# A change to a kernel

A Trainium2 kernel in raw Bass. Each change is traced through the code before it is run; then its result is given, and at the end why.

## The inputs

From the reference program:

~~~python
D_MODEL = 2048
BATCH = 1
SEQ = 256
DEPTH = 2
CHUNK = 64
N_META = 16
N_MIXERS = 2
N_S5_LAYERS = (DEPTH + 1) // 2
N_ATT_LAYERS = DEPTH // 2
EPS = 1e-6
S5_WIDTH = D_MODEL // 2
S5_GROUP = 16
S5_GROUPS = S5_WIDTH // S5_GROUP
S5_STATE = 64
DT_MIN = 1e-3
DT_MAX = 1e-1
HEAD_DIM = 64
N_HEADS = D_MODEL // HEAD_DIM
N_KV = N_HEADS // 8
GQA = N_HEADS // N_KV
Q_WIDTH = N_HEADS * HEAD_DIM
KV_WIDTH = N_KV * HEAD_DIM
WINDOW = 128
WINDOW_CHUNKS = WINDOW // CHUNK
REL_BUCKETS = 32
REL_MAX_DIST = 128
D_FF = 4 * D_MODEL
kernel_name = "hybrid_s5_swa_sink_streaming_trunk"
~~~

The reference program's inputs, by name, type and shape:

~~~text
x: float32 [1, 256, 2048]
meta_tokens: float32 [16, 2048]
norm_mix_gain: float32 [2, 2048]
norm_mlp_gain: float32 [2, 2048]
s5_w_in: float32 [1, 2048, 1024]
s5_log_dt: float32 [1, 64]
s5_a_re: float32 [1, 64, 64]
s5_a_im: float32 [1, 64, 64]
s5_b_re: float32 [1, 64, 64, 16]
s5_b_im: float32 [1, 64, 64, 16]
s5_c_re: float32 [1, 64, 16, 64]
s5_c_im: float32 [1, 64, 16, 64]
s5_d: float32 [1, 1024]
s5_w_glu: float32 [1, 1024, 1024]
s5_b_glu: float32 [1, 1024]
s5_w_out: float32 [1, 1024, 2048]
attn_w_qkv: float32 [1, 2048, 2560]
attn_q_gain: float32 [1, 64]
attn_k_gain: float32 [1, 64]
attn_sinks: float32 [1, 32]
attn_w_o: float32 [1, 2048, 2048]
rel_bias_table: float32 [32, 32]
mlp_w1: float32 [2, 2048, 8192]
mlp_w2: float32 [2, 8192, 2048]
~~~

## The kernel

This version passes the check below. Parts that the changes do not touch are left out, as marked.

~~~python
import math
from contextlib import ExitStack
import numpy as np
import concourse.bass as bass
from concourse import mybir
F32, F32R, I32 = mybir.dt.float32, mybir.dt.float32r, mybir.dt.int32
ACT, ALU, AX = mybir.ActivationFunctionType, mybir.AluOpType, mybir.AxisListType
D, NMETA, SEQ = 2048, 16, 256
L = NMETA + SEQ
KT = D // 128
DFF = 4 * D
EPS = 1e-6
# ... lines 13 to 15 left out
CHUNKS = L // 2
HD, NH, NKV = 64, 32, 4
CHUNK, NC = 64, SEQ // 64
HEADS = NH // NKV
KEYS = 2 * CHUNK + NMETA
RING = 4
QKVW = D + 2 * NKV * HD
H_IN, H_GLU, H_OUT, H_MLP0 = 0, 16, 24, 40
H_QKV = H_MLP0 + 256
H_WO = H_QKV + 40
H_MLP1 = H_WO + 32
# ... lines 27 to 33 stand in the diff
V_GAIN, V_D, V_BGLU, V_QG, V_KG, NVEC = 0, 64, 72, 80, 81, 82
REL0 = L - 1
NREL = REL0 + CHUNK
NEG = -1.0e30
# ... lines 38 to 55 left out
def trunk(nc, x, meta, g_mix, g_mlp, w_in, log_dt, a_re, a_im, b_re, b_im, c_re, c_im, d_skip,
# ... lines 57 to 60 left out
    def sem(name):
        if name not in sems:
            sems[name] = ctx.enter_context(nc.semaphore(name))
        return sems[name]
    def sb(name, shape, dt=F32):
        return ctx.enter_context(nc.sbuf_tensor(name, shape, dt))
    def at(offset, name, shape, dt=F32):
        with ExitStack() as st:
            if offset:
                st.enter_context(nc.sbuf_tensor(f"below_{name}", [128, offset // 4], F32))
            return st.enter_context(nc.sbuf_tensor(name, shape, dt))
    def view(ap, dims):
        return bass.AP(ap.tensor, ap.offset, [list(ap.ap[0])] + [list(d) for d in dims])
    with ctx:
# ... lines 75 to 79 left out
        vecs = sb("vecs", [128, NVEC])
        hbglu = sb("hbglu", [128, 8])
        sinkb = sb("sinkb", [128, NH])
        var = sb("var", [128, L])
        rs0 = sb("rs0", [128, L])
        rstd = sb("rstd", [128, L])
        acc = ctx.enter_context(nc.psum_tensor("acc", [128, 8, 512], F32))
        ident, ones, block64 = cst[:, 0, :], cst[:, 1, :], cst[:, 2, :]
        mask2, mask32 = cst[:, 3, :], cst[:, 4, :]
        steps, mask8 = cst[:, 5, 0:25], cst[:, 5, 32:40]
        HG, A0, AR = 0, 34816, 52224
        hg_hi = at(HG, "hg_hi", [128, KT, L], F32R)
        hg_lo = at(HG + 17408, "hg_lo", [128, KT, L], F32R)
# ... lines 93 to 126 left out
        yb = at(AR + 33792 + 13056, "yb", [128, 2, L])
        tb = at(AR + 33792 + 15232, "tb", [128, L])
        ghb = at(AR + 50176 + 4352, "ghb", [128, 2, L])
        thb = at(AR + 50176 + 6528, "thb", [128, L])
# ... lines 131 to 151 stand in the diff
        vw = at(A0, "vw", [128, NC, NKV, HD])
        vm = at(A0 + 4096, "vm", [128, NKV, HEADS, HD])
        kvb = at(A0 + 12288, "kvb", [128, 4, L])
        o_hi = at(HG, "o_hi", [128, KT, SEQ], F32R)
        o_lo = at(HG + 17408, "o_lo", [128, KT, SEQ], F32R)
# ... lines 157 to 159 left out
        ob = at(AR + 17408, "ob", [128, 8, 512])
        bias_dram = nc.dram_tensor("bias_by_distance", (NH, NREL), F32, kind="Internal").ap()
        s_raw = [sem(f"raw_landed{k}") for k in range(RING)]
# ... lines 163 to 165 left out
        def load_half(sp, h0, i, src):
            if h0 >= RING:
                sp.wait_ge(sem("lo_split"), half(h0 - RING + 1, i))
            sp.dma_start(raw[:, h0 % RING, :, :], src).then_inc(s_raw[h0 % RING], 16)
        def split_hi(act, h0, i=None):
            k = h0 % RING
            n = 16 * (h0 // RING + 1)
            act.wait_ge(s_raw[k], n if i is None else n + 16 * (32 // RING) * i)
            if h0 >= RING:
                act.wait_ge(sem("half_used"), half(h0 - RING + 1, i))
            nc.scalar.activation(whi[:, k, :, :], raw[:, k, :, :], ACT.Copy).then_inc(sem("hi_split"), 1)
        def split_lo(dve, h0, i=None):
            k = h0 % RING
# ... lines 179 to 194 stand in the diff
            if g0 >= 2:
                pe.wait_ge(sem("group_out"), g0 - 1 if gi is None else g0 - 1 + 6 * gi)
            for j in range(halves):
                if ready:
                    ready(j)
                mm_half(pe, h0 + j, i, g0 % 2, xh, xl, 2 * j, cols, j == 0, j == halves - 1)
        def norm_act(act, k, g, cols, written):
            act.wait_ge(*written)
            for t in range(4 * g, 4 * g + 4):
                last = nc.scalar.activation(gained[k][0][:, t, cols], h[:, t, cols], ACT.Copy,
                                            scale=vecs[:, V_GAIN + 16 * k + t:V_GAIN + 16 * k + t + 1])
            last.then_inc(sem("hg_hi_ready"), 1)
            if 4 * k + g > 0:
                act.wait_ge(sem("ssq_ready"), 4 * k + g)
            nc.scalar.activation(sqb[:, :, cols], h[:, 4 * g:4 * g + 4, cols],
                                 ACT.Square).then_inc(sem("sq_ready"), 1)
        def norm_dve(dve, k, g, cols):
            dve.wait_ge(sem("hg_hi_ready"), 4 * k + g + 1)
            for t in range(4 * g, 4 * g + 4):
                last = nc.vector.scalar_tensor_tensor(
# ... lines 215 to 217 left out
            last.then_inc(sem("hg_ready"), 1)
            dve.wait_ge(sem("sq_ready"), 4 * k + g + 1)
            nc.vector.tensor_reduce(out=ssq[:, g, cols], in_=sqb[:, :, cols].rearrange("p t n -> p n t"),
                                    axis=AX.X, op=ALU.add).then_inc(sem("ssq_ready"), 1)
        def norm_pe(pe, k, bank, cols):
            n = cols.stop - cols.start
            for g in range(4):
                pe.wait_ge(sem("ssq_ready"), 4 * k + g + 1)
                m = nc.tensor.matmul(acc[:, bank, 0:n], ones, ssq[:, g, cols], start=g == 0, stop=g == 3)
            m.then_inc(sem("stat_ready"), 1)
        chain = [0]
        def link(ins):
            chain[0] += 1
            ins.then_inc(sem("dve_chain"), 1)
            nc.vector.wait_ge(sem("dve_chain"), chain[0])
        def newton(y, v, t):
            link(nc.vector.scalar_tensor_tensor(out=t, in0=v, scalar=-0.5, in1=y, op0=ALU.mult, op1=ALU.mult))
            link(nc.vector.tensor_tensor(t, t, y, ALU.mult))
            link(nc.vector.scalar_tensor_tensor(out=y, in0=t, scalar=1.5, in1=y, op0=ALU.add, op1=ALU.mult))
# ... lines 237 to 241 left out
                                    ALU.add).then_inc(sem("var_ready"), 1)
# ... lines 243 to 245 left out
        def norm_rstd_act(act, k, cols):
            act.wait_ge(sem("var_ready"), k + 1)
            nc.scalar.activation(rs0[:, cols], var[:, cols], ACT.Ln).then_inc(sem("ln_ready"), 1)
            act.wait_ge(sem("ln_ready"), k + 1)
            nc.scalar.activation(rs0[:, cols], rs0[:, cols], ACT.Exp, scale=-0.5).then_inc(sem("rs0_ready"), 1)
        STAT_BANK = [7, 4 * ((G_MLP0 + 1) % 2), 4 * ((G_QKV + 1) % 2), 4 * ((G_MLP1 + 1) % 2)]
# ... lines 252 to 258 left out
                def ready(j):
                    if i is None and c == 0 and g == 0 and j % 2 == 0:
                        pe.wait_ge(sem("hg_ready"), 4 * k + j // 2 + 1)
                if i is None and c == 0 and g == 1:
                    pe.wait_ge(sem("group_out"), g0)
                    norm_pe(pe, k, STAT_BANK[k], cols)
                    pe.wait_ge(sem("var_ready"), k + 1)
                mm_group(pe, h0 + 8 * g, i, g0 + g, i, *gained[k], 8, cols, ready)
            for g in range(4):
                def ready(j):
                    if g == 0 and j % 2 == 0:
                        pe.wait_ge(sem("a_ready"), c_val(16 * layer + j // 2 + 1, 2))
# ... lines 271 to 286 left out
                    dve.wait_ge(sem("half_used"), half(h0 + j + 1, i))
# ... lines 288 to 294 left out
                            op0=ALU.max, op1=ALU.mult).then_inc(sem("group_out"), 1)
                    else:
                        g = ends - 2
                        dve.wait_ge(sem("group_out"), g0 + ends - 5 if i is None else g0 + ends - 5 + 6 * i)
                        dst = h[:, 4 * g:4 * g + 4, cols]
                        nc.vector.tensor_tensor(dst, dst, src, ALU.add).then_inc(sem("group_out"), 1)
# ... lines 301 to 317 left out
                    act.wait_ge(sem("group_out"), g0 + ends + 1 if i is None else g0 + ends + 1 + 6 * i)
# ... lines 319 to 325 left out
                    norm_act(act, 2, ends - 2, ALLT, (sem("group_out"), g0 + ends + 1))
# ... lines 327 to 376 left out
                    sp.wait_ge(sem("ob_act" if tb == 0 else "ob_dve"), g + 1)
# ... lines 378 to 381 left out
        def _(pe):
# ... lines 383 to 421 left out
                    pe.wait_ge(sem("hg_ready"), j // 2 + 1)
# ... lines 423 to 430 left out
            pe.wait_ge(sem("var_ready"), 1)
# ... lines 432 to 435 left out
                    pe.wait_ge(sem("group_out"), k // 2 + 1)
# ... lines 437 to 448 left out
            def s5_in(i):
# ... lines 450 to 454 left out
                for part in range(2):
                    for r in range(2):
                        for a in range(4):
                            rows = slice(32 * a, 32 * a + 32)
                            m = nc.tensor.matmul(acc[:, a, CHUNKS * part:CHUNKS * (part + 1)],
                                                 wb[rows, i, 1 - r, part, :], u[rows, i, r::2],
                                                 start=part == 0 and r == 0, stop=r == 1,
                                                 skip_group_check=True)
# ... lines 463 to 488 left out
            for g in range(2):
                if g == 1:
                    pe.wait_ge(sem("y_read"), CT)
                def ready(j):
                    if g == 0:
                        pe.wait_ge(sem("g_ready"), 2 * j + 2)
                mm_group(pe, H_GLU + 4 * g, None, G_GLU + g, None, g_hi, g_lo, 4, ALLT, ready)
            for g in range(4):
                def ready(j):
                    if g == 0 and j % 2 == 0:
                        pe.wait_ge(sem("z_ready"), j // 2 + 1)
                mm_group(pe, H_OUT + 4 * g, None, G_OUT + g, None, a_hi, a_lo, 4, ALLT, ready)
            mlp_pe(pe, H_MLP0, G_MLP0, 0, 0, None, ALLT)
            with pe.Fori(1, 7) as c:
                mlp_pe(pe, H_MLP0, G_MLP0, 0, None, c, ALLT)
            mlp_pe(pe, H_MLP0, G_MLP0, 0, 7, None, ALLT)
            def kv_stats():
                pe.wait_ge(sem("group_out"), G_QKV + 1)
# ... lines 507 to 577 stand in the diff
                        o = acc[rows, 7, :].rearrange("p (t c q) -> p t c q", t=4, c=2)[:, :, cp, :]
                        nc.tensor.matmul(o, vw[:, 2 * pr + cp, n, :],
                                         ptw[:, par::2, CHUNK * cp:CHUNK * cp + CHUNK],
                                         start=cp == 0, stop=False, skip_group_check=True)
                    for t in range(4):
# ... lines 583 to 601 stand in the diff
            mlp_pe(pe, H_MLP1, G_MLP1, 1, 7, None, REAL)
            for g in range(4):
                if g % 2 == 0:
# ... lines 605 to 611 stand in the diff
        def _(act):
            act.dma_start(tbl[:, :], rel_table).then_inc(sem("bias_in_landed"), 16)
            act.dma_start(oh[:, :], onehot).then_inc(sem("bias_in_landed"), 16)
            act.dma_start(cst[:, :, :], consts.rearrange("p (a b) -> p a b", a=6)).then_inc(sem("cst_landed"), 16)
            rows = [(16 * k, (g_mix, g_mlp)[k % 2][k // 2].rearrange("(a b) -> a b", b=128)) for k in range(4)]
# ... lines 617 to 632 left out
            act.dma_start(sinkb[:, :], bass.AP(sinks.tensor, sinks.offset, [[0, 128], [1, NH]])).then_inc(sem("sink_landed"), 16)
            act.wait_ge(sem("start_out"), 1)
            act.dma_start(bias_dram, biast[:, :]).then_inc(sem("bias_stored"), 16)
            for g in range(4):
                norm_act(act, 0, g, ALLT, (sem("x_out"), g + 1))
# ... lines 638 to 664 left out
            for j in range(8):
                split_hi(act, H_GLU + j + RING)
                if j % 4 == 3:
                    g = j // 4
                    act.wait_ge(sem("half_used"), H_GLU + j + 1)
                    if g:
                        act.wait_ge(sem("z_ready"), g)
                    for n in range(4):
                        last = nc.scalar.activation(rbuf[:, n, :], acc[:, 4 * ((G_GLU + g) % 2) + n, 0:L], ACT.Tanh,
                                                    scale=0.5, bias=hbglu[:, 4 * g + n:4 * g + n + 1])
                    last.then_inc(sem("glu_tanh"), 1)
                    act.wait_ge(sem("group_out"), G_GLU + g + 1)
                    nc.scalar.activation(a_hi[:, 4 * g:4 * g + 4, :], rbuf[:, :, :], ACT.Copy,
                                         scale=0.5).then_inc(sem("z_hi_ready"), 1)
            for j in range(16):
                split_hi(act, H_OUT + j + RING)
                if j % 4 == 3:
                    norm_act(act, 1, j // 4, ALLT, (sem("group_out"), G_OUT + j // 4 + 1))
            act.wait_ge(sem("bias_stored"), 16)
            bd = bias_dram
            for par in range(2):
                act.dma_start(bias_w[64 * par:64 * par + 64, :, :],
                              bass.AP(bd.tensor, REL0 - 2 * CHUNK + 1, [[1, 64], [NREL, NH], [1, 128]])).then_inc(sem("bias_landed"), 16)
            for pr in range(2):
                for par in range(2):
                    first = REL0 - NMETA - CHUNK * (2 * pr + par + 1) + 1
                    act.dma_start(bias_m[64 * par:64 * par + 64, pr, :, :],
                                  bass.AP(bd.tensor, first, [[1, 64], [NREL, NH], [1, NMETA]])).then_inc(sem("bias_landed"), 16)
# ... lines 693 to 696 left out
            def inverse_root(v, y, ready, n, done):
                act.wait_ge(sem(ready), n)
                nc.scalar.activation(y, v, ACT.Ln).then_inc(sem(done + "_ln"), 1)
                act.wait_ge(sem(done + "_ln"), n)
# ... lines 701 to 721 stand in the diff
                act.wait_ge(sem("max_ready"), s + 1)
                if s >= 2:
                    act.wait_ge(sem("p_ready"), s - 1)
                for hh in range(HEADS):
# ... lines 726 to 748 stand in the diff
            with act.Fori(1, 7) as c:
                mlp_act(act, H_MLP1, G_MLP1, 1, None, c, REAL, False)
# ... lines 751 to 757 stand in the diff
            def plink(ins):
                pchain[0] += 1
                ins.then_inc(sem("pool_chain"), 1)
                pool.wait_ge(sem("pool_chain"), pchain[0])
# ... lines 762 to 810 left out
            for s in range(8):
                b = 6 * (s % 2)
                pool.wait_ge(sem("rden_ready"), s + 1)
                if s:
                    pool.wait_ge(sem("t_ready"), s)
# ... lines 816 to 820 left out
        def _(dve):
            v = nc.vector
            tt, ts, stt = v.tensor_tensor, v.tensor_scalar, v.scalar_tensor_tensor
            dve.wait_ge(sem("par_landed"), 48)
            v.tensor_copy(prow[:, 2, :].rearrange("q (g p) -> q g p", g=2),
                          view(dtrow[:, :], [[1, 2], [0, STATE]])).then_inc(sem("dt_spread"), 1)
            dve.wait_ge(sem("start_tr"), 1)
            v.tensor_copy(biast[:, :], acc[0:NH, 7, 0:NREL]).then_inc(sem("start_out"), 1)
            dve.wait_ge(sem("start_tr"), 2)
            v.tensor_copy(vecs[:, :], acc[:, 6, 0:NVEC]).then_inc(sem("start_out"), 1)
            def x_out(b):
                dve.wait_ge(sem("x_tr"), b + 1)
                v.tensor_copy(h[:, 4 * b:4 * b + 4, :], acc[:, 4 * (b % 2):4 * (b % 2) + 4, 0:L]).then_inc(sem("x_out"), 1)
# ... lines 834 to 837 left out
            split_lo(dve, 0)
            x_out(3)
            for g in range(1, 4):
                norm_dve(dve, 0, g, ALLT)
# ... lines 842 to 848 stand in the diff
                    op = v.tensor_copy(prm[:, 0:3, :], acc[:, 4, 0:3 * PAIRS])
                elif n < 3:
                    op = v.tensor_copy(bt[:, n - 1, :, :], acc[:, 4 + n, :])
                else:
                    q = n - 3
                    bank = 7 if q == 0 else 3 + q
                    dst = cc[:, q // 2, 4 * (q % 2):4 * (q % 2) + 4, :]
# ... lines 856 to 958 left out
            dve.wait_ge(sem("half_used"), H_IN + 16)
            for g in range(2):
                tt(u[:, 4 * g:4 * g + 4, :], acc[:, 4 * g:4 * g + 4, 0:L], view(rstd[:, :], [[0, 4], [1, L]]),
                   ALU.mult).then_inc(sem("group_out"), 1)
# ... lines 963 to 1021 left out
            for j in range(8):
                split_lo(dve, H_GLU + j + RING)
                if j % 4 == 3:
# ... lines 1025 to 1031 left out
                    tt(rbuf[:, :, :], rbuf[:, :, :], asq[:, :, :], ALU.mult).then_inc(sem("group_out"), 1)
                    dve.wait_ge(sem("z_hi_ready"), g + 1)
                    stt(out=a_lo[:, 4 * g:4 * g + 4, :], in0=rbuf[:, :, :], scalar=0.5,
                        in1=a_hi[:, 4 * g:4 * g + 4, :], op0=ALU.mult, op1=ALU.subtract).then_inc(sem("z_ready"), 1)
            def residual(G, g, cols):
                n = cols.stop - cols.start
                dst = h[:, 4 * g:4 * g + 4, cols]
                tt(dst, dst, acc[:, 4 * ((G + g) % 2):4 * ((G + g) % 2) + 4, 0:n], ALU.add).then_inc(sem("group_out"), 1)
            for j in range(16):
                if j % 4 == 3:
                    dve.wait_ge(sem("half_used"), H_OUT + j + 1)
                    residual(G_OUT, j // 4, ALLT)
                split_lo(dve, H_OUT + j + RING)
                if j % 4 == 3:
                    norm_dve(dve, 1, j // 4, ALLT)
            mlp_dve(dve, H_MLP0, G_MLP0, 0, 0, None, ALLT, False)
# ... lines 1048 to 1066 stand in the diff
                    if g == 0:
                        norm_rstd_dve(dve, 2, ALLT)
                    dve.wait_ge(sem("half_used"), H_QKV + j + 1)
                    b = 4 * ((G_QKV + g) % 2)
                    if g == 0:
                        tt(kvb[:, :, :], acc[:, b:b + 4, 0:L], view(rstd[:, :], [[0, 4], [1, L]]),
                           ALU.mult).then_inc(sem("group_out"), 1)
                        dve.wait_ge(sem("group_out"), G_QKV + 1)
                        dve.wait_ge(sem("kv_zero"), 1)
                        v.tensor_copy(vpad[:, :, 0:NMETA], kvb[:, 2:4, 0:NMETA])
                        v.tensor_copy(vpad[:, :, NMETA + CHUNK:], kvb[:, 2:4, NMETA:])
                        v.tensor_copy(vmd[:, :, :, :], view(kvb[:, 2:4, 0:NMETA], [[L, 2], [0, HEADS], [1, NMETA]])
# ... lines 1079 to 1095 stand in the diff
                    dve.wait_ge(sem("k_root"), 1)
                    newton(ky[:, :, :], kv_[:, :, :], ksq[:, :, :])
                    for n in range(NKV):
                        ps = slice(64 * (n % 2), 64 * (n % 2) + 64)
                        for dst, src in ((slice(0, NMETA), slice(0, NMETA)), (slice(NMETA + CHUNK, None), slice(NMETA, L))):
# ... lines 1101 to 1158 stand in the diff
            with dve.Fori(1, 7) as c:
                mlp_dve(dve, H_MLP1, G_MLP1, 1, None, c, REAL, False)
# ... lines 1161 to 1167 stand in the diff
def kernel(**inputs):
    import concourse.bacc as bacc
    from concourse.bass_utils import run_bass_kernel_spmd
    nc = bacc.Bacc("TRN2", target_bir_lowering=False, num_devices=1)
# ... lines 1172 to 1181 left out
~~~

## The check

Each version is built for the chip and then run in the instruction-level simulator with its race detector on. The run must end, and the outputs must be finite and agree with the reference within bounds. A version can fail by a data race, a semaphore race, a deadlock, NaN or inf, wrong values, a read of memory that it has not written, or a refusal by the build. The simulator fills memory that was never written with NaN and refuses most reads of bytes that still belong to an earlier tile. The race detector takes semaphore waits and drains, with what follows from them, as order. Queue order serves between TensorE's matmuls and transposes, except in the row-tile case below; on another engine it does not order a compute instruction's write after an earlier compute instruction's read, whatever the distance. It also counts as data races, when nothing orders them, two engines on one PSUM bank and 32-partition quadrant, reads included; two matmuls from different row tiles of one tiling mode into one bank and quadrant; and two Pool instructions in which different Q7 cores both read or both write the same 16 partitions, the cores being counted from each operand's start partition. A wait on an engine's compute instruction covers its earlier compute instructions. Most reads of SBUF or PSUM bytes last written under another tensor's name are refused, padding included.

## Change 1, to the kernel above

~~~diff
--- before.py
+++ after.py
@@ -27,7 +27,7 @@
 H_END = H_MLP1 + 256
 G_IN, G_GLU, G_OUT, G_MLP0 = 0, 2, 4, 8
 G_QKV = G_MLP0 + 48
-G_WO = G_QKV + 6
+G_WO = G_QKV + 5
 G_MLP1 = G_WO + 4
 MAGIC = 12582912.0
 MAGIC12 = MAGIC / 4096
@@ -131,21 +131,20 @@
         g_hi = at(HG + 17408, "g_hi", [128, CT, L], F32R)
         g_lo = at(HG + 26112, "g_lo", [128, CT, L], F32R)
         s_sb = [at(AR + 4608 * k, f"s_sb{k}", [128, HEADS, KEYS]) for k in range(2)]
-        e_sb = [at(AR + 9216, "e_sb0", [128, HEADS, KEYS]), at(AR + 68736, "e_sb1", [128, HEADS, KEYS])]
-        pnw = at(AR + 73344, "pnw", [128, HEADS, 128])
-        pnm = at(AR + 77440, "pnm", [128, HEADS, NMETA])
-        ptw = at(AR + 77952, "ptw", [128, HEADS, 128])
-        ptm = at(AR + 82048, "ptm", [128, 128])
-        bias_w = at(AR + 17408, "bias_w", [128, NH, 128])
-        bias_m = at(AR + 33792, "bias_m", [128, 2, NH, NMETA])
-        qn = at(AR + 37888, "qn", [128, KT, SEQ])
-        kk = at(AR + 54272, "kk", [128, NKV, 2, KEYS - 128 + CHUNK + SEQ])
-        vpad = at(AR + 65024, "vpad", [128, 2, NMETA + CHUNK + SEQ])
-        vmd = at(AR + 67712, "vmd", [128, 2, HEADS, NMETA])
-        qraw = at(AR + 68736, "qraw", [128, 4, SEQ])
-        qv = at(AR + 72832, "qv", [128, 4, SEQ])
-        qy = at(AR + 76928, "qy", [128, 4, SEQ])
-        small = at(AR + 82560, "small", [128, 12, HEADS])
+        e_sb = [at(AR + 9216 + 4608 * k, f"e_sb{k}", [128, HEADS, KEYS]) for k in range(2)]
+        bias_w = at(AR + 18432, "bias_w", [128, NH, 128])
+        bias_m = at(AR + 34816, "bias_m", [128, 2, NH, NMETA])
+        qn = at(AR + 38912, "qn", [128, 4, SEQ])
+        kk = at(AR + 43008, "kk", [128, NKV, 2, KEYS - 128 + CHUNK + SEQ])
+        pnw = at(AR + 53760, "pnw", [128, HEADS, 128])
+        pnm = at(AR + 57856, "pnm", [128, HEADS, NMETA])
+        ptw = at(AR + 58368, "ptw", [128, HEADS, 128])
+        ptm = at(AR + 62464, "ptm", [128, 128])
+        small = at(AR + 62976, "small", [128, 18, HEADS])
+        qsq = at(AR + 63552, "qsq", [128, 4, SEQ])
+        o_sb = at(AR + 67648, "o_sb", [128, KT, SEQ])
+        vpad = at(AR + 67648, "vpad", [128, 2, NMETA + CHUNK + SEQ])
+        vmd = at(AR + 70336, "vmd", [128, 2, HEADS, NMETA])
         ksq = at(AR, "ksq", [128, 2, L])
         kv_ = at(AR + 2176, "kv_", [128, 2, L])
         ky = at(AR + 4352, "ky", [128, 2, L])
@@ -179,16 +178,17 @@
             dve.wait_ge(sem("hi_split"), half(h0 + 1, i))
             nc.vector.tensor_tensor(wlo[:, k, :, :], raw[:, k, :, :], whi[:, k, :, :],
                                     ALU.subtract).then_inc(sem("lo_split"), 1)
-        def mm_half(pe, h0, i, bset, xh, xl, kt, cols, first, last):
+        def mm_half(pe, h0, i, bset, xh, xl, kt, cols, first, last, packed=False):
             pe.wait_ge(sem("lo_split"), half(h0 + 1, i))
             k, n_tok = h0 % RING, cols.stop - cols.start
             for n in range(4):
                 for t in range(2):
                     for j, (w, xx) in enumerate(((whi, xh), (whi, xl), (wlo, xh))):
-                        m = nc.tensor.matmul(acc[:, 4 * bset + n, 0:n_tok],
-                                             w[:, k, t, 128 * n:128 * n + 128], xx[:, kt + t, cols],
-                                             start=first and t == 0 and j == 0,
-                                             stop=last and t == 1 and j == 2)
+                        o = acc[:, bset + n // 2, SEQ * (n % 2):SEQ * (n % 2 + 1)] if packed \
+                            else acc[:, 4 * bset + n, 0:n_tok]
+                        m = nc.tensor.matmul(o, w[:, k, t, 128 * n:128 * n + 128], xx[:, kt + t, cols],
+                                             start=first and t == 0 and j == 0 and not (packed and n % 2),
+                                             stop=last and t == 1 and j == 2, skip_group_check=packed)
             m.then_inc(sem("half_used"), 1)
         ALLT, REAL = slice(0, L), slice(NMETA, L)
         def mm_group(pe, h0, i, g0, gi, xh, xl, halves, cols, ready=None):
@@ -507,71 +507,54 @@
                 pe.wait_ge(sem("ksq_ready"), 1)
                 pe.wait_ge(sem("v_spread"), 1)
                 for t in range(2):
-                    nc.tensor.matmul(acc[:, t, 0:L], block64, ksq[:, t, :], start=True, stop=True)
+                    nc.tensor.matmul(acc[:, 4 + t, 0:L], block64, ksq[:, t, :], start=True, stop=True)
                     for c in range(NC):
-                        tr(acc[:, 2 + t, 128 * c:128 * c + 128],
+                        tr(acc[:, 6 + t, 128 * c:128 * c + 128],
                            vpad[:, t, NMETA + CHUNK * c:NMETA + CHUNK * c + 128], ident)
-                    m = tr(acc[:, t, 384:512], vmd[:, t, :, :].rearrange("p a b -> p (a b)"), ident)
+                    m = tr(acc[:, 4 + t, 384:512], vmd[:, t, :, :].rearrange("p a b -> p (a b)"), ident)
                 m.then_inc(sem("kv_stat"), 1)
             def q_stat(n):
                 pe.wait_ge(sem("qsq_ready"), n + 1)
-                for b in range(2):
-                    m = nc.tensor.matmul(acc[:, 4 * ((G_QKV + 1 + n) % 2) + b, :], block64,
-                                         qy[:, 2 * b:2 * b + 2, :], start=True, stop=True)
+                if n:
+                    pe.wait_ge(sem("o_out"), 2 * n)
+                for pr in range(2):
+                    for t in range(4):
+                        m = nc.tensor.matmul(acc[:, 7, 8 * pr + 2 * t:8 * pr + 2 * t + 2],
+                                             qsq[:, t, 128 * pr:128 * pr + 128], block64[:, 0::64],
+                                             start=True, stop=True, skip_group_check=True)
                 m.then_inc(sem("q_stat"), 1)
-            for g in range(5):
-                if g == 1:
-                    pe.wait_ge(sem("group_out"), G_QKV)
-                    norm_pe(pe, 2, STAT_BANK[2], ALLT)
-                    pe.wait_ge(sem("var_ready"), 3)
-                if g == 2:
-                    pe.wait_ge(sem("kv_read"), 1)
-                if g >= 3:
-                    pe.wait_ge(sem("qv_ready"), g - 2)
-                def ready(j):
-                    if g == 0 and j % 2 == 0:
-                        pe.wait_ge(sem("hg_ready"), 8 + j // 2 + 1)
-                    if j == 4 and g == 1:
-                        kv_stats()
-                    if j == 4 and g >= 2:
-                        q_stat(g - 2)
-                mm_group(pe, H_QKV + 8 * g, None, G_QKV + g, None, hg_hi, hg_lo, 8,
-                         ALLT if g == 0 else REAL, ready)
-            pe.wait_ge(sem("group_out"), G_QKV + 5)
-            q_stat(3)
             def scores(s):
                 n, pr = s // 2, s % 2
                 if s == 0:
                     pe.wait_ge(sem("kk_landed"), 64)
-                    pe.wait_ge(sem("qv_ready"), 4)
                 else:
                     pe.wait_ge(sem("s_read"), s)
-                pe.wait_ge(sem("q_ready"), n + 1)
                 for t in range(4):
-                    nc.tensor.matmul(acc[:, t, 256:288], qn[:, 4 * n + t, 128 * pr:128 * pr + 128],
+                    nc.tensor.matmul(acc[:, 6, 32 * t:32 * t + 32], qn[:, t, 128 * pr:128 * pr + 128],
                                      kk[:, n, :, 0:NMETA], start=True, stop=True, skip_group_check=True)
+                for t in range(4):
                     for cp in range(2):
                         c = 2 * pr + cp
-                        m = nc.tensor.matmul(acc[64 * cp:64 * cp + 64, t, 0:256],
-                                             qn[:, 4 * n + t, CHUNK * c:CHUNK * c + CHUNK],
+                        m = nc.tensor.matmul(acc[64 * cp:64 * cp + 64, 4 + t // 2, 256 * (t % 2):256 * (t % 2) + 256],
+                                             qn[:, t, CHUNK * c:CHUNK * c + CHUNK],
                                              kk[:, n, :, NMETA + CHUNK * c:NMETA + CHUNK * c + 128],
-                                             start=False, stop=True, skip_group_check=True)
+                                             start=True, stop=True, skip_group_check=True)
                 m.then_inc(sem("s_ready"), 1)
             def turn_probs(s):
                 pe.wait_ge(sem("p_ready"), s + 1)
-                if s == 0:
-                    pe.wait_ge(sem("qv_ready"), 4)
-                else:
+                if s % 2 == 0:
+                    pe.wait_ge(sem("s_read"), s + 2)
+                if s:
                     pe.wait_ge(sem("pt_ready"), s)
                 for hh in range(HEADS):
-                    tr(acc[:, 4 + hh // 4, 128 * (hh % 4):128 * (hh % 4) + 128], pnw[:, hh, :], ident)
-                tr(acc[:, 6, 0:128], pnm[:, :, :].rearrange("p a b -> p (a b)"),
+                    tr(acc[:, 2 + hh // 4, 128 * (hh % 4):128 * (hh % 4) + 128], pnw[:, hh, :], ident)
+                tr(acc[:, 6, 128:256], pnm[:, :, :].rearrange("p a b -> p (a b)"),
                    ident).then_inc(sem("t_ready"), 1)
             def values(s):
                 n, pr = s // 2, s % 2
                 pe.wait_ge(sem("pt_ready"), s + 1)
                 if s:
-                    pe.wait_ge(sem("o_ready"), s)
+                    pe.wait_ge(sem("o_out"), s)
                 for par in range(2):
                     rows = slice(64 * par, 64 * par + 64)
                     for cp in range(2):
@@ -583,19 +566,52 @@
                         m = nc.tensor.matmul(acc[rows, 7, 128 * t:128 * t + 128], vm[:, n, 2 * t + par, :],
                                              ptm[:, :], start=False, stop=True, skip_group_check=True)
                 m.then_inc(sem("o_made"), 1)
-            for s in range(10):
-                if s < 8:
-                    scores(s)
-                if s >= 2:
-                    values(s - 2)
-                if 1 <= s < 9:
-                    turn_probs(s - 1)
-            pe.wait_ge(sem("s_read"), 8)
-            for g in range(4):
+            def attend(n, j):
+                last = n == NKV - 1
+                if j == 0:
+                    q_stat(n)
+                    scores(2 * n)
+                if j == 2:
+                    scores(2 * n + 1)
+                if j == 3:
+                    turn_probs(2 * n)
+                if j == 4:
+                    values(2 * n)
+                if j == (5 if last else 6):
+                    turn_probs(2 * n + 1)
+                if j == (5 if last else 7):
+                    values(2 * n + 1)
+            for g in range(5):
+                if g == 1:
+                    pe.wait_ge(sem("group_out"), G_QKV)
+                    norm_pe(pe, 2, STAT_BANK[2], ALLT)
+                    pe.wait_ge(sem("var_ready"), 3)
+                if g >= 1:
+                    pe.wait_ge(sem("group_out"), G_QKV + g)
+                if g == 2:
+                    pe.wait_ge(sem("kv_read"), 1)
                 def ready(j):
                     if g == 0 and j % 2 == 0:
-                        pe.wait_ge(sem("o_ready"), j + 2)
-                mm_group(pe, H_WO + 8 * g, None, G_WO + g, None, o_hi, o_lo, 8, slice(0, SEQ), ready)
+                        pe.wait_ge(sem("hg_ready"), 8 + j // 2 + 1)
+                    if j == 4 and g == 1:
+                        kv_stats()
+                if g == 0:
+                    mm_group(pe, H_QKV, None, G_QKV, None, hg_hi, hg_lo, 8, ALLT, ready)
+                    continue
+                for j in range(8):
+                    ready(j)
+                    mm_half(pe, H_QKV + 8 * g + j, None, 0, hg_hi, hg_lo, 2 * j, REAL, j == 0, j == 7, True)
+                    if g >= 2:
+                        attend(g - 2, j)
+            for g in range(4):
+                if g != 1:
+                    pe.wait_ge(sem("group_out"), G_WO + (g - 1 if g else 0))
+                for j in range(8):
+                    if g == 0 and j % 2 == 0:
+                        pe.wait_ge(sem("o_ready"), j // 2 + 1)
+                    mm_half(pe, H_WO + 8 * g + j, None, 2 * (g % 2), o_hi, o_lo, 2 * j, slice(0, SEQ), j == 0, j == 7, True)
+                    if g == 0:
+                        attend(3, j)
             mlp_pe(pe, H_MLP1, G_MLP1, 1, 0, None, REAL)
             with pe.Fori(1, 7) as c:
                 mlp_pe(pe, H_MLP1, G_MLP1, 1, None, c, REAL)
@@ -605,7 +621,7 @@
                     pe.wait_ge(sem("group_out"), G_MLP1 + 47 + g // 2)
                 for tb in range(2):
                     for t in range(4):
-                        m = tr(acc[:, 2 * g + tb, 128 * t:128 * t + 128],
+                        m = tr(acc[:, (2 * g + tb + 4) % 8, 128 * t:128 * t + 128],
                                h[:, 4 * g + t, NMETA + 128 * tb:NMETA + 128 * tb + 128], ident)
                     m.then_inc(sem("out_tr"), 1)
         @block.scalar
@@ -701,21 +717,7 @@
                 nc.scalar.activation(y, y, ACT.Exp, scale=-0.5).then_inc(sem(done), 1)
             def q_squares(n):
                 act.wait_ge(sem("group_out"), G_QKV + 2 + n)
-                nc.scalar.activation(qy[:, :, :], qraw[:, :, :], ACT.Square).then_inc(sem("qsq_ready"), 1)
-            for j in range(40):
-                split_hi(act, H_QKV + j + RING)
-                g = j // 8
-                if j == 7:
-                    norm_rstd_act(act, 2, ALLT)
-                    act.wait_ge(sem("group_out"), G_QKV + 1)
-                    nc.scalar.activation(ksq[:, :, :], kvb[:, 0:2, :], ACT.Square).then_inc(sem("ksq_ready"), 1)
-                if j % 8 == 7 and g >= 1:
-                    q_squares(g - 1)
-                if j == 13:
-                    inverse_root(kv_[:, :, :], ky[:, :, :], "kv_mean", 1, "k_root")
-                if j % 8 == 5 and g >= 2:
-                    inverse_root(qv[:, :, :], qy[:, :, :], "qv_ready", g - 1, "q_root")
-            inverse_root(qv[:, :, :], qy[:, :, :], "qv_ready", 4, "q_root")
+                nc.scalar.activation(qsq[:, :, :], qn[:, :, :], ACT.Square).then_inc(sem("qsq_ready"), 1)
             def exps(s):
                 e, p = e_sb[s % 2], s_sb[s % 2]
                 b = 6 * (s % 2)
@@ -726,23 +728,64 @@
                     nc.scalar.activation(e[:, hh, :], p[:, hh, :], ACT.Exp, bias=small[:, b + 1, hh:hh + 1],
                                          accum_out=small[:, b + 3, hh:hh + 1])
                 nc.scalar.activation(small[:, b + 4, :], small[:, b + 2, :], ACT.Exp).then_inc(sem("exp_ready"), 1)
-            for s in range(10):
-                if s < 8:
-                    exps(s)
-                if s >= 2:
-                    n, pr = (s - 2) // 2, s % 2
-                    act.wait_ge(sem("o_made"), s - 1)
-                    nc.scalar.activation(o_hi[:, 4 * n:4 * n + 4, 128 * pr:128 * pr + 128],
-                                         acc[:, 7, :].rearrange("p (t q) -> p t q", t=4), ACT.Copy).then_inc(sem("o_hi_ready"), 1)
-                if 1 <= s < 9:
-                    act.wait_ge(sem("t_ready"), s)
-                    nc.scalar.activation(ptw[:, :, :].rearrange("p h (c q) -> p (h c) q", q=CHUNK)[:, :, ::-1],
-                                         acc[:, 4:6, :].rearrange("p b (t q) -> p (b t) q", q=CHUNK), ACT.Copy)
-                    nc.scalar.activation(ptm[:, :].rearrange("p (c q) -> p c q", q=CHUNK)[:, :, ::-1],
-                                         acc[:, 6, 0:128].rearrange("p (c q) -> p c q", q=CHUNK),
-                                         ACT.Copy).then_inc(sem("pt_ready"), 1)
+            def turned(s):
+                act.wait_ge(sem("t_ready"), s + 1)
+                nc.scalar.activation(ptw[:, :, :].rearrange("p h (c q) -> p (h c) q", q=CHUNK)[:, :, ::-1],
+                                     acc[:, 2:4, :].rearrange("p b (t q) -> p (b t) q", q=CHUNK), ACT.Copy)
+                nc.scalar.activation(ptm[:, :].rearrange("p (c q) -> p c q", q=CHUNK)[:, :, ::-1],
+                                     acc[:, 6, 128:256].rearrange("p (c q) -> p c q", q=CHUNK),
+                                     ACT.Copy).then_inc(sem("pt_ready"), 1)
+            def out_rows(s):
+                n, pr = s // 2, s % 2
+                act.wait_ge(sem("o_made"), s + 1)
+                nc.scalar.activation(o_sb[:, 4 * n:4 * n + 4, 128 * pr:128 * pr + 128],
+                                     acc[:, 7, :].rearrange("p (t q) -> p t q", t=4), ACT.Copy).then_inc(sem("o_out"), 1)
+            def out_hi(n):
+                act.wait_ge(sem("o_out"), 2 * n + 2)
+                if n == 0:
+                    act.wait_ge(sem("half_used"), H_WO)
+                nc.scalar.activation(o_hi[:, 4 * n:4 * n + 4, :], o_sb[:, 4 * n:4 * n + 4, :],
+                                     ACT.Copy).then_inc(sem("o_hi_ready"), 1)
+            def attend(n, j):
+                last = n == NKV - 1
+                if j == 0:
+                    if n:
+                        out_rows(2 * n - 1)
+                    if last:
+                        for m in range(3):
+                            out_hi(m)
+                    rq = small[:, 12:14, :]
+                    inverse_root(small[:, 14:16, :], rq, "qv_ready", n + 1, "q_root")
+                if j == 1:
+                    exps(2 * n)
+                if j == 3:
+                    turned(2 * n)
+                if j == 4:
+                    exps(2 * n + 1)
+                if j == 5:
+                    out_rows(2 * n)
+                if j == (5 if last else 6):
+                    turned(2 * n + 1)
+                if last and j == 5:
+                    out_rows(7)
+                    out_hi(3)
+            for j in range(40):
+                split_hi(act, H_QKV + j + RING)
+                g = j // 8
+                if j == 7:
+                    norm_rstd_act(act, 2, ALLT)
+                    act.wait_ge(sem("group_out"), G_QKV + 1)
+                    nc.scalar.activation(ksq[:, :, :], kvb[:, 0:2, :], ACT.Square).then_inc(sem("ksq_ready"), 1)
+                if j % 8 == 7 and g >= 1:
+                    q_squares(g - 1)
+                if g >= 2:
+                    attend(g - 2, j % 8)
+                if j == 13:
+                    inverse_root(kv_[:, :, :], ky[:, :, :], "kv_mean", 1, "k_root")
             for j in range(32):
                 split_hi(act, H_WO + j + RING)
+                if j < 8:
+                    attend(3, j)
                 if j % 8 == 7:
                     norm_act(act, 3, j // 8, REAL, (sem("group_out"), G_WO + j // 8 + 1))
             mlp_act(act, H_MLP1, G_MLP1, 1, 0, None, REAL, False)
@@ -751,7 +794,7 @@
             mlp_act(act, H_MLP1, G_MLP1, 1, 7, None, REAL, True)
             for g in range(4):
                 act.wait_ge(sem("out_tr"), 2 * g + 1)
-                nc.scalar.activation(ob[:, 2 * g, :], acc[:, 2 * g, :], ACT.Copy).then_inc(sem("ob_act"), 1)
+                nc.scalar.activation(ob[:, 2 * g, :], acc[:, (2 * g + 4) % 8, :], ACT.Copy).then_inc(sem("ob_act"), 1)
         @block.gpsimd
         def _(pool):
             pchain = [0]
@@ -842,7 +885,8 @@
                 split_lo(dve, g)
             dve.wait_ge(sem("start_out"), 2)
             ts(hbglu[:, :], vecs[:, V_BGLU:V_BGLU + 8], 0.5, None, ALU.mult)
-            link(ts(vecs[:, V_QG:V_QG + 1], vecs[:, V_QG:V_QG + 1], HD ** -0.5, None, ALU.mult))
+            link(stt(out=vecs[:, V_KG:V_KG + 1], in0=vecs[:, V_QG:V_QG + 1], scalar=HD ** -0.5,
+                     in1=vecs[:, V_KG:V_KG + 1], op0=ALU.mult, op1=ALU.mult))
             def par_out(n):
                 dve.wait_ge(sem("par_tr"), n + 1)
                 if n == 0:
@@ -1048,19 +1092,61 @@
             with dve.Fori(1, 7) as c:
                 mlp_dve(dve, H_MLP0, G_MLP0, 0, None, c, ALLT, False)
             mlp_dve(dve, H_MLP0, G_MLP0, 0, 7, None, ALLT, True)
-            def q_norm(n):
-                t = qn[:, 4 * n:4 * n + 4, :]
+            def q_root(n):
+                dve.wait_ge(sem("q_stat"), n + 1)
+                var_q, root, t = small[:, 14:16, :], small[:, 12:14, :], small[:, 16:18, :]
+                ts(var_q, acc[:, 7, 0:16].rearrange("p (c h) -> p c h", c=2), EPS, None,
+                   ALU.add).then_inc(sem("qv_ready"), 1)
                 dve.wait_ge(sem("q_root"), n + 1)
-                newton(qy[:, :, :], qv[:, :, :], t)
-                def by_chunk(a):
-                    return a.rearrange("p t (c q) -> p (t c) q", q=CHUNK)
-                stt(out=by_chunk(t)[:, :, ::-1], in0=by_chunk(qraw[:, :, :]), scalar=vecs[:, V_QG:V_QG + 1],
-                    in1=by_chunk(qy[:, :, :]), op0=ALU.mult, op1=ALU.mult).then_inc(sem("q_ready"), 1)
-            def q_mean(n):
-                dve.wait_ge(sem("q_stat"), n + 1)
-                b = 4 * ((G_QKV + 1 + n) % 2)
-                ts(qv[:, :, :].rearrange("p (b t) n -> p b (t n)", b=2), acc[:, b:b + 2, :], EPS, None,
-                   ALU.add).then_inc(sem("qv_ready"), 1)
+                newton(root, var_q, t)
+            def softmax_max(s):
+                n, pr, b = s // 2, s % 2, 6 * (s % 2)
+                p = s_sb[s % 2]
+                dve.wait_ge(sem("s_ready"), s + 1)
+                if s >= 2:
+                    dve.wait_ge(sem("exp_ready"), s - 1)
+                root = small[:, 12 + pr, :]
+                tt(p[:, :, 0:128], acc[:, 4:6, :].rearrange("p b (t k) -> p (b t) k", k=128),
+                   view(root, [[1, HEADS], [0, 128]]), ALU.mult)
+                tt(p[:, :, 128:KEYS], acc[:, 6, 0:128].rearrange("p (h k) -> p h k", k=NMETA),
+                   view(root, [[1, HEADS], [0, NMETA]]), ALU.mult).then_inc(sem("s_read"), 1)
+                dve.wait_ge(sem("s_read"), s + 1)
+                tt(p[:, :, 0:128], p[:, :, 0:128], bias_w[:, 8 * n:8 * n + 8, :], ALU.add)
+                link(tt(p[:, :, 128:KEYS], p[:, :, 128:KEYS], bias_m[:, pr, 8 * n:8 * n + 8, :], ALU.add))
+                if pr == 0:
+                    link(v.memset(p[0:64, :, 0:CHUNK], NEG))
+                link(v.tensor_reduce(out=small[:, b, :], in_=p[:, :, :], axis=AX.X, op=ALU.max))
+                sk = sinkb[:, 8 * n:8 * n + 8]
+                link(tt(small[:, b, :], small[:, b, :], sk, ALU.max))
+                link(ts(small[:, b + 1, :], small[:, b, :], -1.0, None, ALU.mult))
+                tt(small[:, b + 2, :], sk, small[:, b + 1, :], ALU.add).then_inc(sem("max_ready"), 1)
+            def softmax_den(s):
+                b = 6 * (s % 2)
+                dve.wait_ge(sem("exp_ready"), s + 1)
+                link(tt(small[:, b + 3, :], small[:, b + 3, :], small[:, b + 4, :], ALU.add))
+                v.reciprocal(small[:, b + 5, :], small[:, b + 3, :]).then_inc(sem("rden_ready"), 1)
+            def out_low(n):
+                dve.wait_ge(sem("o_hi_ready"), n + 1)
+                rows = (slice(None), slice(4 * n, 4 * n + 4))
+                tt(o_lo[rows], o_sb[rows], o_hi[rows], ALU.subtract).then_inc(sem("o_ready"), 1)
+            def attend(n, j):
+                last = n == NKV - 1
+                if j == 0:
+                    if last:
+                        for m in range(3):
+                            out_low(m)
+                    if n == 0:
+                        dve.wait_ge(sem("bias_landed"), 96)
+                        dve.wait_ge(sem("sink_landed"), 16)
+                    q_root(n)
+                    softmax_max(2 * n)
+                if j == 2:
+                    softmax_den(2 * n)
+                    softmax_max(2 * n + 1)
+                if j == 4:
+                    softmax_den(2 * n + 1)
+                if j == 5 and last:
+                    out_low(3)
             for j in range(40):
                 g = j // 8
                 if j % 8 == 7:
@@ -1079,17 +1165,18 @@
                                       ).then_inc(sem("v_spread"), 1)
                     else:
                         if g > 1:
-                            dve.wait_ge(sem("q_ready"), g - 1)
-                        tt(qraw[:, :, :], acc[:, b:b + 4, 0:SEQ], view(rstd[:, REAL], [[0, 4], [1, SEQ]]),
-                           ALU.mult).then_inc(sem("group_out"), 2 if g == 4 else 1)
+                            dve.wait_ge(sem("s_ready"), 2 * g - 2)
+                        tt(qn[:, :, :].rearrange("p t (c q) -> p (t c) q", q=CHUNK)[:, :, ::-1],
+                           acc[:, 0:2, :].rearrange("p b (c q) -> p (b c) q", q=CHUNK),
+                           view(rstd[:, REAL], [[0, 4], [1, SEQ]]), ALU.mult).then_inc(sem("group_out"), 1)
                 split_lo(dve, H_QKV + j + RING)
                 if j == 12:
                     dve.wait_ge(sem("kv_stat"), 1)
-                    ts(kv_[:, :, :], acc[:, 0:2, 0:L], EPS, None, ALU.add).then_inc(sem("kv_mean"), 1)
+                    ts(kv_[:, :, :], acc[:, 4:6, 0:L], EPS, None, ALU.add).then_inc(sem("kv_mean"), 1)
                     v.tensor_copy(vw[:, :, :, :].rearrange("p c (t n) d -> p t c (n d)", t=2),
-                                  acc[:, 2:4, :].rearrange("p t (c e) -> p t c e", c=NC))
+                                  acc[:, 6:8, :].rearrange("p t (c e) -> p t c e", c=NC))
                     for t in range(2):
-                        op = tt(vm[:, 2 * t:2 * t + 2, :, :], view(acc[:, t, 384:512], [[HD, 2], [0, HEADS], [1, HD]]),
+                        op = tt(vm[:, 2 * t:2 * t + 2, :, :], view(acc[:, 4 + t, 384:512], [[HD, 2], [0, HEADS], [1, HD]]),
                                 view(mask8, [[0, 2], [1, HEADS], [0, HD]]), ALU.mult)
                     op.then_inc(sem("kv_read"), 1)
                 if j == 14:
@@ -1101,58 +1188,18 @@
                             op = stt(out=kk[ps, n, n % 2, dst], in0=kvb[ps, n // 2, src], scalar=vecs[ps, V_KG:V_KG + 1],
                                      in1=ky[ps, n // 2, src], op0=ALU.mult, op1=ALU.mult)
                     op.then_inc(sem("kk_half"), 1)
-                if j % 8 == 4 and g >= 2:
-                    q_mean(g - 2)
-                if j % 8 == 6 and g >= 2:
-                    q_norm(g - 2)
-            q_mean(3)
-            q_norm(3)
-            dve.wait_ge(sem("bias_landed"), 96)
-            dve.wait_ge(sem("sink_landed"), 16)
-            def softmax_max(s):
-                n, pr, b = s // 2, s % 2, 6 * (s % 2)
-                p = s_sb[s % 2]
-                dve.wait_ge(sem("s_ready"), s + 1)
-                if s >= 2:
-                    dve.wait_ge(sem("exp_ready"), s - 1)
-                tt(p[:, :, 0:128].rearrange("p (t h) k -> p t h k", h=2),
-                   acc[:, 0:4, 0:256].rearrange("p t (h k) -> p t h k", h=2),
-                   bias_w[:, 8 * n:8 * n + 8, :].rearrange("p (t h) k -> p t h k", h=2), ALU.add)
-                tt(p[:, :, 128:KEYS].rearrange("p (t h) k -> p t h k", h=2),
-                   acc[:, 0:4, 256:288].rearrange("p t (h k) -> p t h k", h=2),
-                   bias_m[:, pr, 8 * n:8 * n + 8, :].rearrange("p (t h) k -> p t h k", h=2),
-                   ALU.add).then_inc(sem("s_read"), 1)
-                dve.wait_ge(sem("s_read"), s + 1)
-                if pr == 0:
-                    link(v.memset(p[0:64, :, 0:CHUNK], NEG))
-                link(v.tensor_reduce(out=small[:, b, :], in_=p[:, :, :], axis=AX.X, op=ALU.max))
-                sk = sinkb[:, 8 * n:8 * n + 8]
-                link(tt(small[:, b, :], small[:, b, :], sk, ALU.max))
-                link(ts(small[:, b + 1, :], small[:, b, :], -1.0, None, ALU.mult))
-                tt(small[:, b + 2, :], sk, small[:, b + 1, :], ALU.add).then_inc(sem("max_ready"), 1)
-            def softmax_den(s):
-                b = 6 * (s % 2)
-                dve.wait_ge(sem("exp_ready"), s + 1)
-                link(tt(small[:, b + 3, :], small[:, b + 3, :], small[:, b + 4, :], ALU.add))
-                v.reciprocal(small[:, b + 5, :], small[:, b + 3, :]).then_inc(sem("rden_ready"), 1)
-            def out_low(s):
-                n, pr = s // 2, s % 2
-                dve.wait_ge(sem("o_hi_ready"), s + 1)
-                cols = (slice(None), slice(4 * n, 4 * n + 4), slice(128 * pr, 128 * pr + 128))
-                tt(o_lo[cols], acc[:, 7, :].rearrange("p (t q) -> p t q", t=4), o_hi[cols],
-                   ALU.subtract).then_inc(sem("o_ready"), 1)
-            for s in range(10):
-                if s < 8:
-                    softmax_max(s)
-                if 1 <= s < 9:
-                    softmax_den(s - 1)
-                if s >= 2:
-                    out_low(s - 2)
+                if g >= 2:
+                    attend(g - 2, j % 8)
             for j in range(32):
                 if j % 8 == 7:
                     dve.wait_ge(sem("half_used"), H_WO + j + 1)
-                    residual(G_WO, j // 8, REAL)
+                    g, b = j // 8, 2 * (j // 8 % 2)
+                    dst = h[:, 4 * g:4 * g + 4, REAL]
+                    tt(dst, dst, acc[:, b:b + 2, :].rearrange("p b (t n) -> p (b t) n", t=2),
+                       ALU.add).then_inc(sem("group_out"), 1)
                 split_lo(dve, H_WO + j + RING)
+                if j < 8:
+                    attend(3, j)
                 if j % 8 == 7:
                     norm_dve(dve, 3, j // 8, REAL)
             mlp_dve(dve, H_MLP1, G_MLP1, 1, 0, None, REAL, False)
@@ -1161,7 +1208,7 @@
             mlp_dve(dve, H_MLP1, G_MLP1, 1, 7, None, REAL, True)
             for g in range(4):
                 dve.wait_ge(sem("out_tr"), 2 * g + 2)
-                v.tensor_copy(ob[:, 2 * g + 1, :], acc[:, 2 * g + 1, :]).then_inc(sem("ob_dve"), 1)
+                v.tensor_copy(ob[:, 2 * g + 1, :], acc[:, (2 * g + 5) % 8, :]).then_inc(sem("ob_dve"), 1)
 _INS = ["x", "meta_tokens", "norm_mix_gain", "norm_mlp_gain", "s5_w_in", "s5_log_dt", "s5_a_re", "s5_a_im",
         "s5_b_re", "s5_b_im", "s5_c_re", "s5_c_im", "s5_d", "s5_w_glu", "s5_b_glu", "s5_w_out", "attn_w_qkv",
         "attn_q_gain", "attn_k_gain", "attn_sinks", "attn_w_o", "rel_bias_table", "mlp_w1", "mlp_w2"]
~~~

### Trace

1. Inventory, in diff order.
- `G_WO = G_QKV + 5`: `group_out` numbering from the WO groups on.
- Buffers: `e_sb`, `bias_w`, `bias_m`, `kk`, `pnw`, `pnm`, `ptw`, `ptm`, `small` move. `qn` shrinks to [128, 4, SEQ], `small` grows to 18 rows, `qsq` and `o_sb` are new, and `vpad` and `vmd` lie under `o_sb`. `qraw`, `qv`, `qy` go.
- `mm_half`: `packed` puts two 256-column groups into one bank.
- `kv_stats`: banks 4 to 7. `q_stat`: bank 7, columns 0:16. `scores`: banks 4, 5, 6. `turn_probs`: banks 2, 3, 6. `values`: wait on `o_out`.
- PE loops: attention is cut up by `attend(n, j)` behind the halves of QKV groups 2 to 4 and WO group 0. WO uses packed banks 0,1 and 2,3.
- Output transposes: banks rotated by 4.
- ACT: `turned`, `out_rows`, `out_hi`, `attend`, interleaved with `split_hi`.
- DVE: query gain folded into `V_KG`, `q_root`, score scaling by `root`, `out_low(n)`, `attend`, interleaved with `split_lo`.

2. Layout sums. From AR: `e_sb` 9216 to 18432, `bias_w` to 34816, `bias_m` to 38912, `qn` to 43008, `kk` 4·2·336·4 = 10752 to 53760, `pnw` to 57856, `pnm` to 58368, `ptw` to 62464, `ptm` to 62976, `small` 576 bytes to 63552, `qsq` to 67648, `o_sb` 16384 to 84032. No overlap except `o_sb` on `vpad`/`vmd`. The old top was 82944, so growth is 1088 bytes. Whether the shifted bias tables, loaded before the first MLP, meet MLP buffers rests on left-out lines.

3. Can two packed groups in one bank damage each other? In the first half, n=0, t=0, j=0 has `start=True`; n=1 begins with `start=False` by `not (packed and n % 2)`. The Trainium skill's PSUM page says a start clears the bits of the whole bank, and a later non-start matmul overwrites where they are clear. Columns 256:512 are therefore overwritten first and accumulated after. n=2 starts bank 1 in the same way. The packing computes correctly.

4. Bank 4 at `kv_stats`: `STAT_BANK[2]` is 4·(57 % 2) = 4, and PE waits `var_ready` 3 before group 1. Banks 4 to 7 go to DVE, which ends with `kv_read`; PE waits for it at g=2. Bank 7 then takes `q_stat(0)`. That hand-over is ordered.

5. First attention round, n=0, PE halves 16 to 23. After half 16, `q_stat(0)` waits `qsq_ready` 1. ACT gives it at j=15 after `group_out` 58, which DVE raises at j=15. DVE at j=16 runs `split_lo` of half 20, then `q_root(0)`; ACT at j=16 runs the inverse root after `qv_ready` 1. `softmax_max(0)` needs `s_ready` 1, and `scores(0)` depends on nothing DVE does later. After half 18, `scores(1)` waits `s_read` 1. `turn_probs(0)` after half 19 waits `p_ready` 1 and `s_read` 2, both reachable: DVE at j=18 makes `rden_ready` 1 and reads scores 1. `values(0)` waits `pt_ready` 1 from ACT j=19. The round can finish.

6. Bank 6 holds scores in 0:128 and transposes in 128:256. Can DVE and ACT read it together? `turn_probs(0)` waits `s_read` 2, so both score reads are over. `scores(2)` comes after `values(1)`, which waits `pt_ready` 2, so ACT's reads are over. No collision there.

7. Bank 7 next trip: `q_stat(1)` waits `o_out` 2. ACT raises it in `attend(1, 0)` through `out_rows(1)`, whose `o_made` 2 comes from PE's `attend(0, 7)`. `qn` for n=1 is overwritten at DVE j=23 after `s_ready` 2·2−2 = 2, that is, after both reads by scores, with `q_stat(0)` earlier on the PE queue. The middle trip holds.

8. Last round, n=3, at WO group 0. Who unlocks its first half? PE at g=0, j=0:
`pe.wait_ge(sem("o_ready"), j // 2 + 1)`, so `o_ready` 1, before `mm_half(pe, H_WO + 0, ...)`.
`o_ready` is raised only in `out_low`. The DVE calls to it are `out_low(0..2)` in `attend(3, 0)` and `out_low(3)` in `attend(3, 5)`. `out_low(0)` waits `o_hi_ready` 1, raised only by ACT's `out_hi(0)`. ACT calls that only under `if last` in `attend(3, 0)`.

9. What stands before it on ACT? The WO loop begins at j=0 with
`split_hi(act, H_WO + j + RING)`, and then `attend(3, j)`.
`split_hi` of half H_WO+4 executes `act.wait_ge(sem("half_used"), half(h0 - RING + 1, i))`, that is, `half(H_WO + 1)`. The body of `half` is left out. Direct waits such as `dve.wait_ge(sem("half_used"), H_WO + j + 1)` count plain halves outside Fori, and slot k of `whi` was last used by half H_WO+0, so the wait must mean that PE has finished half H_WO+0.

10. Could an earlier increment supply it? The QKV loop on ACT ends at j=39 with half H_QKV+43 = H_WO+3, since H_WO = H_QKV + 40. `half_used` is raised once per `mm_half`; after QKV it is H_WO. Nothing else printed raises it between. `attend(2, 7)` on ACT and on DVE does nothing.

11. The cycle: PE half H_WO+0 waits `o_ready` 1; this needs DVE `out_low(0)`; that needs ACT `out_hi(0)`; ACT stands in front of it at `split_hi` of half H_WO+4; that needs half H_WO+0. DVE is locked as well: `split_lo(dve, H_WO + 4)` precedes its `attend(3, 0)` and waits `hi_split` for that same half. `attend(3, 0)` on PE, too, comes only after half 0. ACT runs its stream in order, so no schedule escapes. In the replaced code all eight `out_low` calls stood before the WO loop on DVE, and the `o_hi` writes before it on ACT, so the edge did not exist.

12. The remaining places, briefly. WO g=1 on banks 2,3 takes no `group_out` wait, but `values(7)` has waited `pt_ready` 8, so ACT has read them. Group 4's evacuation raises `group_out` to 61 = G_WO, matching the constant. The folded gain works: `kk` carries both gains, and `root` scales the raw scores.

13. Weighing: the wait cycle at the start of the WO loop is certain and arithmetic, and everything traced before it is ordered. The only open item ahead of it is the shifted bias region against left-out buffers, which the printed lines do not show to be a fault. The forecast is a hang: PE waits for ever on `o_ready` 1 while ACT waits on `half_used` H_WO+1.

Verdict before the run: it deadlocks (chance of passing: 3 in 100).

### Result

The version deadlocked.

~~~text
DeadlockException: Deadlock detected!
simulate(): machine quiescent with 15 timeline(s) still parked — deadlock:
  Core 0: PE waits for DVE, DVE waits for ACT, ACT waits for PE.
  The program has branches, so an instruction said to be still to come may never run.
  Core 0: PE is stuck at I-6187 (EventSemaphore, just before kernel.py:189): o_ready (Sem156) is 0 and must be >= 1. DVE I-12651 (T
~~~

## Trying a fix

Step 11 found it. The message has PE stuck with `o_ready` at 0, needing 1, and the ring PE on DVE, DVE on ACT, ACT on PE. It is cut inside DVE I-12651. Round 3 must precede the split of its slot on ACT and DVE.

~~~diff
--- before.py
+++ after.py
@@ -784,7 +784,7 @@
                     inverse_root(kv_[:, :, :], ky[:, :, :], "kv_mean", 1, "k_root")
             for j in range(32):
-                split_hi(act, H_WO + j + RING)
                 if j < 8:
                     attend(3, j)
+                split_hi(act, H_WO + j + RING)
                 if j % 8 == 7:
                     norm_act(act, 3, j // 8, REAL, (sem("group_out"), G_WO + j // 8 + 1))
@@ -1198,7 +1198,7 @@
                     tt(dst, dst, acc[:, b:b + 2, :].rearrange("p b (t n) -> p (b t) n", t=2),
                        ALU.add).then_inc(sem("group_out"), 1)
-                split_lo(dve, H_WO + j + RING)
                 if j < 8:
                     attend(3, j)
+                split_lo(dve, H_WO + j + RING)
                 if j % 8 == 7:
                     norm_dve(dve, 3, j // 8, REAL)
~~~

At j=0, `out_hi(0)` now needs only finished QKV work, so `out_low(0)` frees PE. Halves H_WO to H_WO+3 were split in the QKV loop; the split at j=0 supplies half H_WO+4, and `values(6)` needs only the ACT work of j=3. Counts are unchanged. The risk lies in code not yet reached: the odd `G_MLP1` of 65 against left-out bank choices, and norm buffers under the new layout. Those seem likely to follow the constants. Chance of passing: 80 in 100.

The patched version passed the check.

The run met no deadlock and no other fault in the simulator; the patched version was not run on a chip. It cures the wait cycle. "Round 3 must precede the split" is too wide: the cycle needed `out_hi(0)` and `out_low(0)` earlier, so at j=1 to 5 the swap is order that the cure does not need, and at j=6 and 7 it changes nothing, since `attend(3, j)` is empty there on both engines. `values(6)` also waits `o_out` 6, from ACT at j=0. Bank choices in left-out lines were guessed.

## Why change 1 failed

The deciding rule comes from the code: each engine runs its own stream in order, so a wait whose increment stands behind that same wait in the chain of streams can never be met. Before the change, no producer of `o_ready` stood behind a split of the WO loop. A chip would hang too; the Trainium skill's page on debugging hangs lists unsatisfiable semaphore waits as a cause (not run).

The trace in hindsight. The forecast was right; steps 8 to 11 decided it and hold. Step 9 rested on the left-out body of `half`; the message's "ACT waits for PE" supports that reading without naming the semaphore. Step 2 left open whether the moved bias tables meet left-out buffers. The failing run does not settle it, but the patched version keeps that layout and passes in the simulator. No second fault showed.

To carry over. When work is interleaved into a loop that prefetches through a ring, check whether the consumer of any iteration, the first above all, waits for something that the producers issue only after a prefetch that itself waits for that iteration or a later one to free a slot.
